# A change to a kernel

A Trainium2 kernel in raw Bass. Each change is traced through the code before it is run; then its result is given, and at the end why.

## The inputs

From the reference program:

~~~python
D_MODEL = 1024
BATCH = 1
SEQ = 512
DEPTH = 2
BRANCH_W = D_MODEL // 2
N_BRANCHES = 3
POOL_WINDOWS = (2, 4, 8, 16)
POOL_GROUPS = 4
POOL_GROUP_W = BRANCH_W // POOL_GROUPS
RET_HEADS = 4
RET_HEAD_DIM = BRANCH_W // RET_HEADS
RET_CHUNK = 128
ROPE_BASE = 10000.0
RWKV_HEAD_DIM = 64
RWKV_HEADS = BRANCH_W // RWKV_HEAD_DIM
RWKV_W_LORA = 64
RWKV_A_LORA = 64
RWKV_SHIFT_W = 3 * BRANCH_W + RWKV_W_LORA + RWKV_A_LORA
IN_SPLIT_SIZES = (BRANCH_W, BRANCH_W, BRANCH_W, BRANCH_W, BRANCH_W, BRANCH_W,
                  RWKV_SHIFT_W, BRANCH_W, N_BRANCHES * D_MODEL)
D_IN = sum(IN_SPLIT_SIZES)
NORM_EPS = 1e-6
RET_NORM_EPS = 1e-5
RWKV_NORM_EPS = 64e-5
DEPTH_2 = 1
HEAD_DIM = 64
N_HEADS_DIL = 8
N_HEADS_FOX = 8
D_DIL = N_HEADS_DIL * HEAD_DIM
D_FOX = N_HEADS_FOX * HEAD_DIM
D_MIX = D_DIL + D_FOX
D_IN_2 = 3 * D_DIL + 3 * D_FOX + N_HEADS_FOX
DILATED_BRANCHES = ((128, 1), (512, 4), (2048, 16))
SEG = 128
BLOCK_Q = 128
N_BUCKETS = 32
MAX_DISTANCE = 2048
def setup_inputs(seed=0):
    out = dict(first_inputs(seed))
    for name, value in second_inputs(seed + 1).items():
        if name != "x":
            out[name + "_2"] = value
    return out
def setup_inputs(seed=0):
    import zlib
    import numpy as np
    out = dict(_drawn_inputs(seed))
    spreads = {}
    factors = {'ret_norm_g': 3.015,
     'rwkv_w2': 4.266,
     'rwkv_a0': 3.454,
     'rwkv_ln_w': 3.297,
     'rwkv_ln_b': 8.0,
     'out_norm_dil_2': 3.667,
     'out_norm_fox_2': 2.961,
     'ffn_norm_2': 3.028,
     'b_router_group_2': 4.818,
     'b_router_expert_2': 8.0,
     'final_norm_2': 2.722}
    for name, (base, spread) in spreads.items():
        noise = np.random.default_rng([zlib.crc32(name.encode()), seed]).standard_normal(out[name].shape)
        drawn = base * np.exp(spread * noise) if base else spread * noise
        out[name] = __import__('jax').numpy.asarray(drawn.astype(out[name].dtype))
    for name, factor in factors.items():
        out[name] = (out[name] * factor).astype(out[name].dtype)
    return out
~~~

## The kernel

This version passes the check below. Parts that the changes do not touch are left out, as marked.

~~~python
import math
from contextlib import ExitStack
import numpy as np
import concourse.bass as bass
from concourse import mybir
F32 = mybir.dt.float32
FR = mybir.dt.float32r
I32 = mybir.dt.int32
ALU = mybir.AluOpType
ACT = mybir.ActivationFunctionType
AX_X = mybir.AxisListType.X
P = 128
T = 512
NT = T // P
# ... lines 15 to 17 left out
CW = W // P
LAYERS = 2
RET_H, RET_D = 4, 128
RW_H, RW_D = 8, 64
# ... lines 22 to 38 left out
GROUPS, PER_GROUP, TOP_K, FF = 4, 8, 2, 256
EXPERTS = GROUPS * PER_GROUP
ROUTE = GROUPS + EXPERTS
SLOT = 64
EXTRA = (T * TOP_K - TOP_K) // SLOT
TILES = EXPERTS + EXTRA
TIERS = -(-T // SLOT) - 1
# ... lines 46 to 48 left out
FIRST, LAYER_B = {}, 0
for _n, _w in [("r", CW), ("wl", 1), ("k", CW), ("lora", 1), ("v", CW), ("pu", CW), ("pg", CW), ("rg", CW), ("tg", CW), ("pool_w", 1),
               ("retq", CW), ("retk", CW), ("retv", CW), ("merge", KD // 2 * 9), ("wo", KD)]:
    FIRST[_n] = LAYER_B
    LAYER_B += _w
WHOLE = (FIRST["lora"], FIRST["pool_w"])
assert LAYER_B % RING == 0
ATT_B = 6 * CW + KD
ADA_BLK = KD * 2 * P
ADA_B = 3 * D // 256
SETUP_B = 2 * D // 256
ADA_PER = 4
_names = [("pool_scale", 4), ("ret_norm_g", 4), ("mu", 13), ("w0", 4), ("a0", 4),
          ("k_k", 4), ("k_a", 4), ("r_k", 4), ("ln_w", 4), ("ln_b", 4)]
PCOL, NPAR = {}, 0
for _n, _w in _names:
    PCOL[_n] = (NPAR, NPAR + _w)
    NPAR += _w
_names = [("c", 8), ("b_first", 16), ("norm_first", 8), ("stage", LAYERS * 32), ("final_g", 8), ("attn_norm", 8), ("out_norm", 8), ("ffn_norm", 8), ("w_f", KD * 8), ("w_route", KD * 36), ("b_route", ROUTE),
          ("b_forget", 1), ("rel", 8)]
GCOL, NGLOB = {}, 0
for _n, _w in _names:
    GCOL[_n] = (NGLOB, NGLOB + _w)
# ... lines 72 to 78 stand in the diff
    NCONST += _w
EARLY_CONST = CCOL["blk64"][0]
def constants():
    i = np.arange(P)
    row, col = i[:, None], i[None, :]
    out = np.zeros((P, NCONST), np.float32)
    def put(name, a):
        out[:, CCOL[name][0]:CCOL[name][1]] = a
    put("ident", np.eye(P))
    put("blk64", row // RW_D == col // RW_D)
    put("mean", np.full((P, P), 1.0 / D))
    put("ones", np.ones((P, P)))
    strict, incl = row < col, row <= col
    put("gram", np.concatenate([strict, incl, strict, incl], 1))
    put("lvl", ((row // SUB) % 2 == 1) & (col // SUB == row // SUB - 1))
    log_gamma = np.log1p(-(2.0 ** (-5.0 - np.arange(RET_H))))
    scale = RET_D ** -0.5
    put("ret_mask", np.concatenate([np.where(incl, np.exp(g * np.maximum(col - row, 0)), 0) * scale
                                    for g in log_gamma], 1))
    put("ret_q", np.concatenate([np.exp(g * (col + 1.0)) + 0 * row for g in log_gamma], 1))
    put("ret_k", np.stack([np.exp(g * (P - 1 - i)) * scale for g in log_gamma], 1))
    put("freq", (np.float32(10000.0) ** (-np.arange(64, dtype=np.float32) / np.float32(64)))[None, :])
    t = np.arange(16)
    put("inv_count", np.concatenate([1.0 / np.minimum(t + 1, w) for w in WINDOWS])[None, :])
    put("off", np.array([OFF, -OFF])[None, :])
    put("causal", np.where(col <= row, 0.0, NEG))
    put("iota", np.arange(SLOT)[None, :])
    put("rev", float(EXPERTS) - np.arange(EXPERTS)[None, :])
    put("eps", RMS_EPS)
    put("eps_sq", RMS_EPS ** 2)
# ... lines 109 to 114 stand in the diff
    d = np.maximum(dist, 0)
    exact = BUCKETS // 2
    log = np.log(np.maximum(d, 1).astype(np.float32) / np.float32(exact)) / np.float32(math.log(MAX_DISTANCE / exact))
    large = np.minimum(exact + (log * np.float32(BUCKETS - exact)).astype(np.int32), BUCKETS - 1)
    bucket = np.where(d < exact, d, large)
    count = sum(((dist >= 0) & (dist % r == 0) & (dist // r <= SEG)).astype(np.int32) for r in DILATIONS)
    out = np.zeros((BUCKETS + 1, DIL_ROW), np.float32)
    out[bucket, np.arange(DIL_ROW)] = dist >= 0
    out[BUCKETS] = np.where(count > 0, np.log(np.maximum(count, 1)), NEG)
    return out
def program(nc, ada, wstream, lparams, gparams, consts, distances, experts, last_norm, x_in, pos_in, out):
    with ExitStack() as ctx:
        one_pass = {}
        def sb(name, shape, dt=F32, split=False):
            tensor = ctx.enter_context(nc.sbuf_tensor(name, shape, dt))
            if split:
                one_pass[name] = nc.alloc_sbuf_tensor_at(name + "_r", shape, FR, offset=nc.sbuf_base - 4 * math.prod(shape[1:]))
# ... lines 132 to 139 left out
        def inc(ins, name, by=1):
            given[name] = given.get(name, 0) + by
            ins.then_inc(SEM[name], by)
# ... lines 143 to 149 left out
        slots = sb("slots", [P, 9, CW, T], split=True)
# ... lines 151 to 154 left out
        w_sb, u_sb = wu_sb[:, 0:T], wu_sb[:, T:2 * T]
        state = sb("state", [P, CW, P], split=True)
        rstd = sb("rstd", [P, T])
        rcol = sb("rcol", [P, 2 * NT])
        gains = sb("gains", [P, 2, KD])
        mods_mem = sb("mods_mem", [P, 2, 32])
        omm = sb("omm", [P, 13 + CW])
        e_end = sb("e_end", [P, CW, NT])
        c_act = sb("c_act", [P, KD])
        posi = sb("posi", [P, NT], I32)
        posf = sb("posf", [P, NT])
        cosT = sb("cosT", [P, NT, 64])
        sinT = sb("sinT", [P, NT, 64])
        hsum = sb("hsum", [P, 32])
        hvar = sb("hvar", [P, 32])
        tile_exp = sb("tile_exp", [P, EXTRA + 1], I32)
        tab_T = sb("tab_T", [P, TILES])
        y_idx = sb("y_idx", [P, TILES], I32)
# ... lines 173 to 178 stand in the diff
        dil_once = dram("dil_once", (DIL_H, DIL_ROW))
        dil_rows = dram("dil_rows", (DIL_H, P * DIL_ROW))
        h_rows_dram = dram("h_rows_dram", (T, D))
        y_tok_dram = dram("y_tok_dram", (TOP_K * T, D))
        banks = ctx.enter_context(nc.psum_tensor("banks", [P, 8, T], F32))
        def par(name, c=None):
            a, b = PCOL[name]
            return lpar[:, a:b] if c is None else lpar[:, a + c:a + c + 1]
        def glob(name, c=None):
            a, b = GCOL[name]
            return gpar[:, a:b] if c is None else gpar[:, a + c:a + c + 1]
        def con(name, c=None):
            a, b = CCOL[name]
            return cst[:, a:b] if c is None else cst[:, a + c:a + c + 1]
        ident = con("ident")
        both_gains, gain_roots = gains[:, 0, :], gains[:, 1, :]
# ... lines 195 to 199 left out
        def to_features(o, cols):
            for n in range(NT):
                mm = nc.tensor.matmul(o[:, n * P:n * P + P], cols[:, n:n + 1].broadcast_to([P, P]), ident, start=True, stop=True)
            return mm
        SL = [slots[:, i] for i in range(9)]
        R_, K_, X1, X2, X3, G_, V_, A_, KK = SL
        gm = gm_mem[:, :].rearrange("p (u k t) -> p u k t", u=8, k=4)
        zt, tt, pt = ztp[:, 0], ztp[:, 1], ztp[:, 2]
        corner = tt
        HALF = P // 2
        UPPER, LOWER = slice(0, HALF), slice(HALF, P)
        flat_x2 = X2.rearrange("p c t -> p (c t)")
        dg_part = pt.rearrange("p u t -> p (u t)").rearrange("p (n h j) -> p n h j", n=NT, h=RW_H)
        dg_rows = wu_sb[:, :].rearrange("p (i j) -> p i j", i=SUB)
        inv_rows = flat_x2[:, 0:SUB * SUB].rearrange("p (i j) -> p i j", i=SUB)
        inv_tmp = flat_x2[:, SUB * SUB:2 * SUB * SUB]
        inv_part = flat_x2[:, SUB * SUB:2 * SUB * SUB].rearrange("p (n h j) -> p n h j", n=NT, h=RW_H)
        b_tok, v_tok, k_tok, y_tok = (s.rearrange("p n f -> p n f") for s in (X1, G_, V_, X2))
        pool_u = gm_mem[:, 0:2048].rearrange("p (c t) -> p c t", c=CW)
        pool_gate = gm_mem[:, 2048:4096].rearrange("p (c t) -> p c t", c=CW)
# ... lines 220 to 225 stand in the diff
        rk_rot, qT, qdT = G_, R_, K_
        kT = gm_mem[:, 0:2048].rearrange("p (h t) -> p h t", h=RET_H)
        rot_tmp = [gm_mem[:, 2048 + 1024 * i:3072 + 1024 * i] for i in range(2)]
        k_tail, o_tok, br_ret, o_sq = X1, V_, X2, G_
        p_ret = [w_sb[:, :], u_sb[:, :]]
        sig_gate = slots[:, 6:9].rearrange("p s c t -> p (s c) t")
        mT = gm_mem[:, :].rearrange("p (c t) -> p c t", c=KD)
        ada_acc = [flat_ztp[:, 2048 + 256 * j:2304 + 256 * j] for j in range(ADA_PER)]
        m_hi = [K_[:, c, :] for c in range(CW)] + [flat_ztp[:, c * T:c * T + T] for c in range(CW)]
        branches, branches_hi = (br_pool, br_ret, br_rwkv), (R_, G_, X1)
        def products(w, x):
            return ((w[0], x[0]), (w[0], x[1]), (w[1], x[0]))
        jobs = []
        def job(name, drained, k):
            jobs.append((name, drained, k))
        for c in range(CW):
            job(f"r{c}", "mixed", 1 + c)
        job("wl", "mixed", 5)
        for c in range(CW):
            job(f"k{c}", "mixed", 6 + c)
        for c in range(CW):
            job(f"z{c}", "g_ready", 1 + c)
        for c in range(CW):
# ... lines 249 to 256 stand in the diff
            job(f"pg{c}", "pg_ready", 1 + c)
        for c in range(CW):
            job(f"bs{c}", "bonus_ready", 1 + c)
        for n in range(NT):
            for g in range(2):
                job(f"dg{n}{g}", "dg_ready", 1 + n)
        for i, what in enumerate("vbk"):
            for n in range(NT):
                job(f"t{what}{n}", "tok_ready", 1 + NT * i + n)
        for c in range(CW):
            job(f"rg{c}", "rg_ready", 1 + c)
        for c in range(CW):
            job(f"tg{c}", "retg_ready", 1 + c)
        for c in range(CW):
            job(f"py{c}", "pool_done", 1 + c)
        for n in range(NT):
            for h in range(RW_H):
# ... lines 274 to 338 left out
        chunk_used += [full_of(f"{w}{c}") for w in ("v", "pu", "pg", "rg", "tg") for c in range(CW)] + [full_of("py3")]
# ... lines 340 to 343 left out
            chunk_used += [full_of(f"b{cp}{i // 3}{i % 3}") for i in (1, 3, 5)]
        chunk_used += [full_of(f"wo{c}") for c in range(KD)]
        assert len(chunk_used) == LAYER_B
        split_count = lambda b: b + 1 - sum(w <= b for w in WHOLE)
        for s in range(RING):
            sem(f"wload{s}", 16 * LAYER_B // RING)
        for b in range(SETUP_B):
            sem(f"ada_loaded{b}")
        for name in ("x_loaded", "const_loaded", "glob_loaded", "pos_loaded", "dist_loaded", "dr_full", "dr_drained", "dr_stored", "dr_spread",
                     "first_step", "ada_summed", "first_mods", "first_sq", "first_sum", "first_root", "first_turn", "first_rstd", "first_spread", "gain_step", "gain_product", "const_rest", "a_high", "a_split"):
            sem(name)
        sem("c_ready")
        sem("rope_step")
        sem("rope_arg")
        sem("rope_ready")
        LAYER_SEMS = []
        for name, per in (("bank_full", NJ), ("params_loaded", 16), ("x_done", 8), ("adaload0", 16 * ADA_B // 2), ("adaload1", 16 * ADA_B // 2),
# ... lines 361 to 368 stand in the diff
                          ("x_kept", 16), ("x_back", 16), ("dg_ready", 4), ("dg_stored", 8 * NT * SUBS), ("dg_gathered", 16), ("inv_step", 2 * SUB - 1), ("inv_ready", 1),
                          ("inv_stored", 16),
                          ("inv_spread", 16 * SUBS), ("z_clear", 4), ("z_init", NT * SUBS),
                          ("gram_ready", 32), ("tinit_ready", 8), ("p_ready", 8 * NL),
                          ("t_ready", 8 * (NL - 1)), ("z_ready", 8 * NL), ("w_ready", 4), ("u_ready", 4), ("y_ready", 4),
                          ("s_added", 3), ("s_ready", 3), ("y_norm", 7), ("y_sqrt", 1), ("y_scaled", 4),
                          ("rwkv_done", 4), ("rg_ready", 4), ("ret_tok", 12), ("retg_ready", 4),
                          ("rot_step", 6), ("rot_ready", 2), ("qT_ready", 4), ("qd_ready", 4), ("kT_ready", 4),
                          ("ktail_ready", 1), ("pret_ready", 4), ("o_ready", 4), ("R_ready", 3), ("o_norm", 7),
                          ("o_sqrt", 1), ("ret_done", 4), ("gate_sig", 24), ("merged", 40),
                          ("w_high", LAYER_B - len(WHOLE)), ("w_split", LAYER_B - len(WHOLE)), ("quarter_used", 9), ("h_high", 8),
                          ("br_high", 3), ("br_split", 3), ("m_high", 8), ("m_split", 8)):
            sem(name, per, layer_ctx)
            LAYER_SEMS.append(name)
        def landed(engine, b, base=0):
            engine.wait_ge(SEM[f"wload{b % RING}"], base + 16 * (b // RING + 1))
            return wmem[:, b % RING]
# ... lines 386 to 451 left out
        def setup_scalar(act):
# ... lines 453 to 459 left out
            nc.scalar.activation(rstd[:, :], banks[:, 1], ACT.Sqrt, bias=con("eps")).then_inc(SEM["first_root"], 1)
            nc.scalar.activation(gain_roots, glob("final_g"), ACT.Square).then_inc(SEM["gain_step"], 1)
            act.wait_ge(SEM["gain_step"], 1)
            nc.scalar.activation(gain_roots, gain_roots, ACT.Sqrt, bias=con("eps")).then_inc(SEM["gain_step"], 1)
# ... lines 464 to 473 left out
        def setup_vector(dve):
# ... lines 475 to 502 left out
            for i, b in enumerate(BY_DVE):
                if i == 3:
                    dve.wait_ge(SEM["first_turn"], 1)
                    v.reciprocal(row_rstd, banks[:, 4, 0:NT]).then_inc(SEM["first_rstd"], 1)
# ... lines 507 to 520 left out
            mods = mods_mem[:, 0]
            v.tensor_tensor(mods[:, 8:24], banks[:, 0, 0:16], glob("b_first"), ALU.add).then_inc(SEM["first_mods"], 1)
            dve.wait_ge(SEM["first_mods"], 1)
            v.scalar_tensor_tensor(mods[:, 24:32], mods[:, 16:24], 1.0, glob("norm_first"), ALU.add, ALU.mult).then_inc(SEM["first_mods"], 1)
        def layer_sync(sp, L):
            def after(name, k):
                sp.wait_ge(SEM[name], L * PER[name] + k)
            def load_chunks(first, end):
                for b in range(first, end):
                    name, count = chunk_used[b]
                    after(name, count)
                    inc(sp.dma_start(wmem[:, b % RING], wstream[L * LAYER_B + b + RING]),
                        f"wload{b % RING}", 16)
            sub_rows = lambda k: slice(k * SUB, k * SUB + SUB)
            flat_x = xT[:, :, :].rearrange("p k t -> p (k t)")
            if L == 0:
                sp.wait_ge(SEM["x_loaded"], 16)
# ... lines 538 to 544 stand in the diff
                    inc(sp.dma_start(dg_dram[k, n:n + 2].rearrange("n h i j -> i (n h) j"),
                                     dg_part[sub_rows(k), n:n + 2].rearrange("i n h j -> i (n h) j")), "dg_stored", 16)
            after("dg_stored", 8 * NT * SUBS)
            inc(sp.dma_start(wu_sb[:, :], dg_dram.rearrange("k n h i j -> (k n h) (i j)")), "dg_gathered", 16)
            load_chunks(FIRST["rg"], FIRST["tg"] + 2)
            after("inv_ready", 1)
            inc(sp.dma_start(inv_dram.rearrange("k n h i j -> (k n h) (i j)"), flat_x2[:, 0:SUB * SUB]), "inv_stored", 16)
            after("inv_stored", 16)
            for k in range(SUBS):
                inc(sp.dma_start(inv_part[sub_rows(k)].rearrange("i n h j -> i (n h) j"),
                                 inv_dram[k].rearrange("n h i j -> i (n h) j")), "inv_spread", 16)
            def load_ada(j):
                inc(sp.dma_start(ada_sb[j % 2], ada[L * ADA_B + SETUP_B + j]),
                    f"adaload{j % 2}", 16)
            load_chunks(FIRST["tg"] + 2, FIRST["merge"] + 6)
            after("rwkv_done", CW)
            load_ada(0)
# ... lines 562 to 564 left out
            for cp in range(1, KD // 2):
                for j in range(ADA_PER):
                    block_j = ADA_PER * (cp - 1) + j
                    to = FIRST["merge"] + 9 * cp + (2, 3, 4, 6)[j]
                    load_chunks(at, to)
# ... lines 570 to 574 left out
            load_chunks(at, LAYER_B)
        def layer_tensor(pe, L):
            state_ = {"job": 0}
            def after(name, k=None):
                pe.wait_ge(SEM[name], L * PER[name] + (PER[name] if k is None else k))
            def open_bank(name):
                j = state_["job"]
                assert jobs[j][0] == name, (name, jobs[j])
                if j >= 8 or L > 0:
                    drained, k = jobs[j - 8][1:]
                    after(drained, k if j >= 8 else k - PER[drained])
                state_["job"] = j + 1
                return banks[:, (L * NJ + j) % 8]
            def full(mm):
                inc(mm, "bank_full")
# ... lines 590 to 638 left out
                for k in range(KD):
                    if c == 0:
                        after("h_ready", k + 1)
                    mm = nc.tensor.matmul(o[c], r(w_hi[:, k, :]), r(hT[:, k, :]), start=False, stop=(k == KD - 1))
                full(mm)
            for c in range(2, CW):
                feature_job(f"r{c}", FIRST["r"] + c)
            feature_job("wl", FIRST["wl"])
            project("k")
            lora = whole(FIRST["lora"])
            after("wl_tanh")
            for name, p0 in (("z", 0), ("a", 64)):
                for c in range(CW):
                    o = open_bank(f"{name}{c}")
                    full(nc.tensor.matmul(o, lora[p0:p0 + 64, c * P:c * P + P], w_sb[p0:p0 + 64, :],
                                          start=True, stop=True))
            project("v")
# ... lines 656 to 664 stand in the diff
            for c in range(CW):
                o = open_bank(f"bs{c}")
                full(nc.tensor.matmul(o, con("blk64"), X3[:, c, :], start=True, stop=True))
            after("ar_ready", 1)
            after("bk_ready", 1)
            for n in range(NT):
                o = [open_bank(f"dg{n}{e}") for e in range(2)]
                for c in range(CW):
                    for e in range(2):
                        half = slice(64 * e, 64 * e + 64)
                        mm = nc.tensor.matmul(o[e][:, c * P:c * P + P], A_[half, c, n * P:n * P + P],
                                              KK[half, c, n * P:n * P + P], start=True, stop=True)
                        if c == CW - 1:
                            full(mm)
            after("mixed")
            for n in range(NT):
                transposes(f"tv{n}", [V_[:, c, n * P:n * P + P] for c in range(CW)])
            for n in range(NT):
                transposes(f"tb{n}", [A_[:, c, n * P:n * P + P] for c in range(CW)])
# ... lines 684 to 686 left out
            project("rg")
# ... lines 688 to 694 left out
            for n in range(NT):
                t0 = n * P
                for h in range(RW_H):
                    o = open_bank(f"gram{n}{h}")
                    p0, c = 64 * (h % 2), h // 2
                    for i, (lhs, rhs) in enumerate(((A_, KK), (A_, R_), (K_, KK), (K_, R_))):
# ... lines 701 to 710 left out
                def value_part(o, k, last):
                    for h in range(RW_H):
                        cols = slice(h * 64, h * 64 + 64)
                        mm = nc.tensor.matmul(o[:, cols], gm[:, h, k, :], v_tok[:, n, cols],
                                              start=(n == 0 and h == 0), stop=(last and h == RW_H - 1), skip_group_check=True)
                    return mm
                for g in range(2):
                    if g == 1:
                        o_w = open_bank(f"w{n}")
                        if n > 0:
                            after("s_ready", n)
                            state_part(o_w, KK)
# ... lines 723 to 767 left out
                for h in range(RW_H):
# ... lines 769 to 780 left out
                for h in range(RW_H):
                    cols = slice(h * 64, h * 64 + 64)
                    mm = nc.tensor.matmul(o_y[:, cols], gm[:, h, 1, :], u_sb[:, cols],
                                          start=False, stop=(h == RW_H - 1), skip_group_check=True)
                full(mm)
                if n < NT - 1:
                    for c in range(CW):
                        cols = slice(c * P, c * P + P)
                        mm = nc.tensor.matmul(o_s[:, cols], b_tok[:, n, cols], u_sb[:, cols],
# ... lines 790 to 881 left out
        def layer_scalar(act, L):
            def after(name, k=None):
                act.wait_ge(SEM[name], L * PER[name] + (PER[name] if k is None else k))
            def bank(name):
                after("bank_full", FULL[name])
                return banks[:, (L * NJ + JOB[name]) % 8]
# ... lines 888 to 911 left out
            high(FIRST["wl"] + RING)
            after("mixed", 5)
            inc(nc.scalar.activation(w_sb[0:64, :], w_sb[0:64, :], ACT.Tanh), "wl_tanh")
            for i, (z, name) in enumerate(((K_, "k"), (V_, "v"))):
                for c in range(CW):
                    m = 5 + 4 * i + c
                    inc(nc.scalar.activation(z[:, c, :], bank(f"{name}{c}"), ACT.Copy, scale=omm[:, m:m + 1]),
                        "mix_scaled")
                    if (name, c) != ("k", CW - 1):
                        high(FIRST[name] + c + RING)
                if name == "k":
                    for c in range(CW):
                        inc(nc.scalar.activation(G_[:, c, :], bank(f"z{c}"), ACT.Sigmoid, bias=par("w0", c)), "g_ready")
                    high(FIRST["k"] + CW - 1 + RING)
                    for c in range(CW):
                        inc(nc.scalar.activation(A_[:, c, :], bank(f"a{c}"), ACT.Sigmoid, bias=par("a0", c)), "a_ready")
                    high(FIRST["lora"] + RING)
# ... lines 929 to 936 stand in the diff
            for c in range(CW):
                inc(nc.scalar.activation(pool_gate[:, c, :], bank(f"pg{c}"), ACT.Silu), "pg_ready")
                high(FIRST["pg"] + c + RING)
                if c == 1:
                    if L == 0:
                        act.wait_ge(SEM["const_rest"], 16)
                    after("g_sum")
                    nc.scalar.activation(e_end[:, :, :], X2[:, :, P - 1:T:P], ACT.Exp, scale=DECAY)
                    inc(nc.scalar.activation(X1[:, :, :], X2[:, :, :], ACT.Exp, scale=-DECAY, bias=con("off", 1)), "exp_minus")
                    after("g_prev")
                    inc(nc.scalar.activation(G_[:, :, :], G_[:, :, :], ACT.Exp, scale=DECAY, bias=con("off", 0)), "exp_prev")
                    after("exp_minus")
                    inc(nc.scalar.activation(X2[:, :, :], X2[:, :, :], ACT.Exp, scale=DECAY, bias=con("off", 0)), "exp_plus")
            for n in range(NT):
                o = [bank(f"dg{n}{e}") for e in range(2)]
                j = (L * NJ + JOB[f"dg{n}0"]) % 8
                for k in range(SUBS):
# ... lines 954 to 967 left out
            after("bonus_ready")
# ... lines 969 to 971 left out
            for c in range(CW):
                inc(nc.scalar.activation(rg_gate[:, c, :], bank(f"rg{c}"), ACT.Silu), "rg_ready")
                high(FIRST["rg"] + c + RING)
# ... lines 975 to 997 left out
            inc(nc.scalar.activation(hvar[:, :], hvar[:, :], ACT.Sqrt), "y_sqrt")
# ... lines 999 to 1010 left out
            inc(nc.scalar.activation(hvar[:, 0:16], hvar[:, 0:16], ACT.Sqrt), "o_sqrt")
# ... lines 1012 to 1045 left out
            if L + 1 < LAYERS:
                inc(nc.scalar.activation(row_rstd, bank("ss")[:, 0:NT], ACT.Sqrt, bias=con("eps")), "rms_sqrt")
                high(LAYER_B + RING - 1)
        def layer_vector(dve, L):
            v = nc.vector
            def after(name, k=None):
                dve.wait_ge(SEM[name], L * PER[name] + (PER[name] if k is None else k))
            def bank(name):
                after("bank_full", FULL[name])
                return banks[:, (L * NJ + JOB[name]) % 8]
            done = {}
            def step(ins, name):
                inc(ins, name)
                done[name] = done.get(name, 0) + 1
                after(name, done[name])
# ... lines 1061 to 1085 left out
                    "mixed")
            for c in range(CW):
                mix(R_[:, c, :], c, f"r{c}")
            mix(w_sb[:, :], 4, "wl")
            for c in range(CW):
                mix(K_[:, c, :], 5 + c, f"k{c}")
            after("mixed", 9)
            for c in range(CW):
                last = v.tensor_scalar(KK[:, c, :], K_[:, c, :], par("k_k", c), None, ALU.mult)
            inc(last, "kk_ready")
            after("kk_ready", 1)
            inc(v.tensor_tensor(X1[:, :, :], KK[:, :, :], KK[:, :, :], ALU.mult), "kk_ready")
            for c in range(CW):
                mix(V_[:, c, :], 9 + c, f"v{c}")
            after("ka_ready")
            step(v.tensor_tensor(K_[:, :, :], K_[:, :, :], X3[:, :, :], ALU.mult), "k_mod")
            for c in range(CW):
# ... lines 1103 to 1113 stand in the diff
                                                ALU.mult, ALU.add)
            step(last, "g_sum")
            inc(v.tensor_tensor(G_[:, :, :], X2[:, :, :], G_[:, :, :], ALU.subtract), "g_prev")
            after("exp_minus")
            inc(v.tensor_tensor(A_[:, :, :], A_[:, :, :], X1[:, :, :], ALU.mult), "bk_ready")
            after("exp_prev")
            inc(v.scalar_tensor_tensor(KK[:, :, :], KK[:, :, :], -1.0, G_[:, :, :], ALU.mult, ALU.mult), "ar_ready")
            inc(v.tensor_tensor(K_[:, :, :], K_[:, :, :], X1[:, :, :], ALU.mult), "bk_ready")
            after("exp_plus")
            inc(v.tensor_tensor(R_[:, :, :], R_[:, :, :], X2[:, :, :], ALU.mult), "ar_ready")
            after("mixed")
            for c in range(CW):
                inc(v.tensor_tensor(X3[:, c, :], bank(f"bs{c}"), V_[:, c, :], ALU.mult), "bonus_ready")
            if L == 0:
                dve.wait_ge(SEM["const_rest"], 16)
                dve.wait_ge(SEM["rope_ready"], 1)
            after("ar_ready")
# ... lines 1131 to 1133 left out
            for i in range(SUB - 1):
                rows, rest = i + 1, SUB - 1 - i
                tmp = inv_tmp[:, 0:rows * rest].rearrange("p (a j) -> p a j", a=rows)
                step(v.tensor_tensor(tmp, inv_rows[:, 0:rows, i:i + 1].broadcast_to([P, rows, rest]),
                                     dg_rows[:, i:i + 1, i + 1:SUB].broadcast_to([P, rows, rest]), ALU.mult), "inv_step")
# ... lines 1139 to 1148 left out
            for n in range(NT):
# ... lines 1150 to 1153 left out
                mask = con("lvl").unsqueeze(1).broadcast_to([P, 4, P])
# ... lines 1155 to 1180 left out
                inc(v.tensor_copy(u_sb[:, :], bank(f"u{n}")), "u_ready")
                if n < NT - 1:
# ... lines 1183 to 1188 left out
                    for c in range(CW):
                        last = v.scalar_tensor_tensor(state[:, c, :], state[:, c, :], e_end[:, c, n:n + 1], con("blk64"),
# ... lines 1191 to 1193 left out
            def head_norm(z, squares, heads, width, eps, name, sqrt_name):
# ... lines 1195 to 1197 left out
                wide = [a.unsqueeze(2).broadcast_to([P, heads, width]) for a in (mean, var)]
# ... lines 1199 to 1204 left out
                step(v.reciprocal(var, var), name)
                step(v.tensor_tensor(z3, z3, wide[1], ALU.mult), name)
            after("y_ready")
            head_norm(y_tok, G_, 32, RW_D, RW_EPS, "y_norm", "y_sqrt")
            for i, (raw, rot) in enumerate(((rq_raw, rq_rot), (rk_raw, rk_rot))):
# ... lines 1210 to 1213 left out
                cs, sn = (a[:, :, :].unsqueeze(2).broadcast_to([P, NT, RET_H, 64]) for a in (cosT, sinT))
# ... lines 1215 to 1222 left out
            for h in range(RET_H):
                o = bank(f"tq{h}").rearrange("p (n t) -> p n t", n=NT)
                after("qT_ready", h + 1)
                decay = con("ret_q")[:, h * P:h * P + P].unsqueeze(1).broadcast_to([P, NT, P])
# ... lines 1227 to 1284 left out
            for cp in range(KD // 2):
# ... lines 1286 to 1292 left out
                for cc in range(2):
                    c = 2 * cp + cc
                    for n in range(3):
# ... lines 1296 to 1298 left out
                        part = (mT[:, c, :], w_sb[:, :], u_sb[:, :])[n]
# ... lines 1300 to 1316 left out
            if L + 1 < LAYERS:
                after("rms_sqrt")
                inc(v.reciprocal(row_rstd, row_rstd), "rms_ready")
        def layer_gpsimd(pool, L):
            g = nc.gpsimd
            def after(name, k):
                pool.wait_ge(SEM[name], L * PER[name] + k)
# ... lines 1324 to 1330 left out
            def step(ins):
                inc(ins, "pool_step")
                count[0] += 1
                after("pool_step", count[0])
# ... lines 1335 to 1370 left out
            low(FIRST["pg"] + 2, FIRST["rg"])
# ... lines 1372 to 1376 left out
            low(FIRST["rg"], FIRST["rg"] + 2)
            window_sums(3)
            window_rest(3)
            low(FIRST["rg"] + 2, FIRST["tg"])
# ... lines 1381 to 1503 left out
        f_sb, f_tmp = w_sb[0:FOX_H, :], u_sb[0:FOX_H, :]
# ... lines 1505 to 1507 left out
        squares_2 = [flat_ztp[:, k * T:k * T + T] for k in range(6)] + [w_sb[:, :], u_sb[:, :]]
# ... lines 1509 to 1513 left out
        PAIRS = TOP_K * NT
# ... lines 1515 to 1523 left out
        best, top, rev_at = cut(NT, 1), cut(TOP_K, NT, 1), cut(TOP_K, NT, 1)
        hot, spread = cut(TOP_K, NT, EXPERTS), cut(TOP_K, NT, EXPERTS)
        chosen, ahead = cut(NT, EXPERTS), cut(NT, EXPERTS)
        over, extra, incl, jump = cut(EXPERTS, TIERS), cut(EXPERTS), cut(EXPERTS), cut(EXPERTS)
        over_at, rank_at, tier_at, pos_at, tile_at = cut(PAIRS, TIERS), cut(PAIRS, 1), cut(PAIRS, 1), cut(PAIRS, 1), cut(PAIRS, 1)
        odds, g_sum, wts, of_tile = cut(NT, 1), cut(NT, 1), cut(NT, TOP_K), cut(EXTRA + 1)
        assert taken[0] <= CW * T
        pos_hot = flat_ztp[:, 0:PAIRS * SLOT].rearrange("p (i s) -> p i s", i=PAIRS)
        tile_id = flat_ztp[:, PAIRS * SLOT:PAIRS * (SLOT + TILES)].rearrange("p (i s) -> p i s", i=PAIRS)
        ends = flat_ztp[:, PAIRS * (SLOT + TILES):PAIRS * (SLOT + TILES) + EXTRA * EXPERTS].rearrange("p (i e) -> p i e", e=EXPERTS)
        first_hot = flat_ztp[:, 3 * T:3 * T + NT * SLOT].rearrange("p (n s) -> p n s", n=NT)
        assert PAIRS * (SLOT + TILES) + EXTRA * EXPERTS <= 3 * T
        LOGIT_BANK, COUNT_BANK, TAB_BANK = 6, 7, 6
        rank_cols, count_cols = slice(32, 32 + EXPERTS), slice(32 + EXPERTS, 32 + 2 * EXPERTS)
        tab_cols = slice(256, 256 + TILES)
# ... lines 1539 to 1580 left out
        def rows_out(pool, y, idx):
            return pool.indirect_dma_start(out=y_tok_dram, out_offset=bass.IndirectOffsetOnAxis(ap=idx, axis=0), in_=y, in_offset=None,
                                           bounds_check=TOP_K * T - 1, oob_is_err=False)
# ... lines 1584 to 1606 left out
        back = [[back_mem[2 * n + k] for k in range(TOP_K)] for n in range(NT)]
# ... lines 1608 to 1614 left out
        with nc.Block() as block:
            @block.sync
            def _(sp):
# ... lines 1618 to 1621 left out
                sp.dma_start(dil_rows.rearrange("h (p y) -> h p y", y=DIL_ROW),
                             dil_once.unsqueeze(1).broadcast_to([DIL_H, P, DIL_ROW])).then_inc(SEM["dr_spread"], 16)
                for b in range(RING, OUT + RING):
# ... lines 1625 to 1630 left out
                    if b == CW + DIL_H + 1:
# ... lines 1632 to 1634 left out
                        sp.dma_start(gm_mem[:, :], negc_once.rearrange("h t -> (h t)").unsqueeze(0).broadcast_to([P, FOX_H * T])) \
# ... lines 1636 to 1673 left out
                def after(name, k):
                    pe.wait_ge(SEM[name], k)
                def open_bank(name):
                    j = at[0]
                    assert att_jobs[j][0] == name, (name, att_jobs[j])
                    if j >= RB:
                        after(*att_jobs[j - RB][1:])
                    at[0] = j + 1
                    return banks[:, j % RB]
                def full(mm):
                    mm.then_inc(SEM["att_full"], 1)
# ... lines 1685 to 1957 left out
            def _(act):
                def after(name, k):
                    act.wait_ge(SEM[name], k)
                def bank(name):
                    act.wait_ge(SEM["att_full"], FULL[name])
                    return banks[:, JOB[name] % RB]
# ... lines 1964 to 1982 left out
                nc.scalar.activation(row_rstd, bank("ss1")[:, 0:NT], ACT.Sqrt, bias=con("eps_sq")).then_inc(SEM["n_root"], 1)
# ... lines 1984 to 1991 left out
                for i, (z, what) in enumerate(((qd, "qd"), (kd, "kd"), (vd, "vd"), (qf, "qf"), (kf, "kf"), (vf, "vf"))):
# ... lines 1993 to 2000 left out
                    for c in range(CW):
# ... lines 2002 to 2018 left out
                        if (what, c) == ("qf", 1):
                            after("n_full", 2)
                            nc.scalar.activation(rcol[:, NT:2 * NT], banks[:, SUM_BANK, 0:NT], ACT.Sqrt, bias=con("eps")).then_inc(SEM["n_root"], 1)
                def token_squares(group):
# ... lines 2023 to 2025 left out
                    nc.scalar.activation(u_sb[:, :], o_tok[group // NT][:, group % NT, :], ACT.Square, scale=(DIL_H * HD) ** -0.5,
                                         accum_out=hvar[:, group:group + 1]).then_inc(SEM["o_sq"], 1)
                def tile_roots(first, end):
                    nc.scalar.activation(hvar[:, first:end], hvar[:, first:end], ACT.Sqrt, bias=con("eps")).then_inc(SEM["o_root"], 1)
# ... lines 2030 to 2067 left out
                nc.scalar.activation(rstd_tok, banks[:, COUNT_BANK, 0:NT], ACT.Sqrt, bias=con("eps")).then_inc(SEM["t_root"], 1)
# ... lines 2069 to 2161 left out
                for n in range(NT):
                    act.wait_ge(SEM["z_added"], TOP_K * (n + 1))
                    nc.scalar.activation(back[n][0], x_rows[:, n, :], ACT.Square, accum_out=z_var[:, n:n + 1]).then_inc(SEM["z_sq"], 1)
                    act.wait_ge(SEM["z_sq"], n + 1)
                    nc.scalar.activation(z_var[:, n:n + 1], z_var[:, n:n + 1], ACT.Sqrt, scale=1.0 / D, bias=con("eps")).then_inc(SEM["z_root"], 1)
            @block.vector
            def _(dve):
                v = nc.vector
                count = {}
                def after(name, k):
                    dve.wait_ge(SEM[name], k)
                def bank(name):
                    dve.wait_ge(SEM["att_full"], FULL[name])
                    return banks[:, JOB[name] % RB]
                def step(ins, name):
                    ins.then_inc(SEM[name], 1)
                    count[name] = count.get(name, 0) + 1
                    after(name, count[name])
# ... lines 2180 to 2182 left out
                def tile_rstd(first, end, k):
                    after("o_root", k)
                    v.reciprocal(hvar[:, first:end], hvar[:, first:end]).then_inc(SEM["o_rstd"], 1)
# ... lines 2186 to 2196 left out
                def gather(group):
# ... lines 2198 to 2201 left out
                    step(v.reciprocal(inv, inv), "o_step")
                    o = banks[:, 6 + group % 2].rearrange("p (h d) -> p h d", h=DIL_H)
                    step(v.tensor_tensor(o_tok[kind][:, tb, :].rearrange("p (h d) -> p h d", h=DIL_H), o,
                                         inv.unsqueeze(2).broadcast_to([P, DIL_H, HD]), ALU.mult), "o_step")
# ... lines 2206 to 2208 left out
                v.reciprocal(row_rstd, row_rstd).then_inc(SEM["n_mean"], 1)
# ... lines 2210 to 2229 left out
                v.reciprocal(rcol[:, NT:2 * NT], rcol[:, NT:2 * NT]).then_inc(SEM["n_mean"], 1)
# ... lines 2231 to 2277 left out
                v.reciprocal(rstd_tok, rstd_tok).then_inc(SEM["t_rstd"], 1)
# ... lines 2279 to 2283 left out
                every = lambda a, width: a.broadcast_to([P, NT, width])
                rowb = lambda a, m=NT: a.unsqueeze(1).broadcast_to([P, m, a.shape[-1]])
                pairs_of = lambda a: a.rearrange("p k n e -> p (k n) e")
                route_op(v.tensor_tensor(lg, banks[:, LOGIT_BANK, 0:NT * ROUTE].rearrange("p (n e) -> p n e", n=NT),
                                         rstd_tok.unsqueeze(2).broadcast_to([P, NT, ROUTE]), ALU.mult))
# ... lines 2289 to 2291 left out
                rev_g, rev_e = rowb(con("rev")[:, 0:GROUPS]), rowb(con("rev"))
# ... lines 2293 to 2298 left out
                route_op(v.scalar_tensor_tensor(em.rearrange("p n (g e) -> p n g e", g=GROUPS),
                                                g_off.unsqueeze(3).broadcast_to([P, NT, GROUPS, PER_GROUP]), -1e30,
                                                experts_.rearrange("p n (g e) -> p n g e", g=GROUPS), ALU.mult, ALU.add))
                for k in range(TOP_K):
# ... lines 2303 to 2319 left out
                beside(v.tensor_tensor(over, total.unsqueeze(2).broadcast_to([P, EXPERTS, TIERS]), rowb(con("tiers"), EXPERTS), ALU.is_gt))
                route_op(v.tensor_tensor(ahead, ahead, rowb(rank_in), ALU.add))
                beside(v.tensor_tensor(first_hot, rowb(con("iota")), ahead[:, :, 0:1].broadcast_to([P, NT, SLOT]), ALU.is_equal))
                beside(v.tensor_reduce(extra.unsqueeze(2), over, AX_X, ALU.add))
                route_op(v.tensor_tensor(spread, hot, ahead.unsqueeze(1).broadcast_to([P, TOP_K, NT, EXPERTS]), ALU.mult))
                v.tensor_tensor(first_hot, first_hot, chosen[:, :, 0:1].broadcast_to([P, NT, SLOT]), ALU.mult).then_inc(SEM["first_hot"], 1)
# ... lines 2326 to 2328 left out
                route_op(v.tensor_tensor(over_at, rank_at.broadcast_to([P, PAIRS, TIERS]), rowb(con("tiers"), PAIRS), ALU.is_ge))
                beside(v.tensor_tensor(spread, hot, jump.unsqueeze(1).unsqueeze(1).broadcast_to([P, TOP_K, NT, EXPERTS]), ALU.mult))
# ... lines 2331 to 2334 left out
                beside(v.tensor_tensor(pos_hot, rowb(con("iota"), PAIRS), pos_at.broadcast_to([P, PAIRS, SLOT]), ALU.is_equal))
# ... lines 2336 to 2339 left out
                route_op(v.tensor_tensor(tile_id, rowb(con("more"), PAIRS), tile_at.broadcast_to([P, PAIRS, TILES]), ALU.is_equal))
                v.tensor_tensor(tile_id, tile_id, con("ids").unsqueeze(2).broadcast_to([P, PAIRS, TILES]), ALU.mult).then_inc(SEM["places_ready"], 1)
# ... lines 2342 to 2349 left out
                route_op(v.tensor_tensor(ends, incl.unsqueeze(1).broadcast_to([P, EXTRA, EXPERTS]),
                                  con("iota")[:, 0:EXTRA].unsqueeze(2).broadcast_to([P, EXTRA, EXPERTS]), ALU.is_le))
                route_op(v.tensor_reduce(of_tile[:, 0:EXTRA].unsqueeze(2), ends, AX_X, ALU.add))
# ... lines 2353 to 2371 left out
                for e in range(EXPERTS):
# ... lines 2373 to 2386 left out
                    if e == 0:
# ... lines 2388 to 2390 left out
                        route_op(v.reciprocal(wts[:, :, 0:1], g_sum))
# ... lines 2392 to 2400 left out
                def again():
                    dve.wait_ge(SEM["again"], 16 * TOP_K * NT)
                further(dve, body, again)
                def added(n):
                    dve.wait_ge(SEM[f"gathered{n}"], 16 * TOP_K)
                    for k in range(TOP_K):
                        v.scalar_tensor_tensor(x_rows[:, n, :], back[n][k], wts[:, n, k:k + 1], x_rows[:, n, :], ALU.mult, ALU.add) \
                            .then_inc(SEM["z_added"], 1)
                        dve.wait_ge(SEM["z_added"], TOP_K * n + k + 1)
                def normed(n):
                    dve.wait_ge(SEM["z_root"], n + 1)
                    v.reciprocal(z_var[:, n:n + 1], z_var[:, n:n + 1]).then_inc(SEM["z_rstd"], 1)
# ... lines 2413 to 2425 left out
            def _(pool):
# ... lines 2427 to 2458 left out
                def again():
                    for n in range(NT):
                        pool.wait_ge(SEM[f"gathered{n}"], 16 * TOP_K)
                        for k in range(TOP_K):
# ... lines 2463 to 2467 left out
def pack(i):
# ... lines 2469 to 2481 left out
    for l in range(LAYERS):
        w_in = f("w_in")[l]
        o = dict(pu=0, pg=512, q=1024, k=1536, v=2048, tg=2560, r=3072, wl=3584, rk=3648, rv=4160, al=4672, rg=4736,
# ... lines 2485 to 2491 left out
        for name in ("rv", "pu", "pg", "rg", "tg"):
# ... lines 2493 to 2525 left out
    gpar += [col(f("final_g")), col(f("attn_norm_2")[0]), col(norms), col(f("ffn_norm_2")[0]),
            kcols(w2[:, 3072:3080]).reshape(P, KD * FOX_H), kcols(w_route).reshape(P, KD * ROUTE), np.broadcast_to(b_route, (P, ROUTE)),
# ... lines 2528 to 2531 left out
    return {
        "ada": np.stack(ada), "wstream": np.stack(stream), "lparams": np.stack(lpar), "gparams": np.concatenate(gpar, 1),
        "consts": constants(), "distances": distance_table(), "experts": experts,
        "last_norm": np.broadcast_to(f("final_norm_2")[None, :], (P, D)),
# ... lines 2536 to 2549 left out
~~~

## The check

Each version is built for the chip and then run in the instruction-level simulator with its race detector on. The run must end, and the outputs must be finite and agree with the reference within bounds. A version can fail by a data race, a semaphore race, a deadlock, NaN or inf, wrong values, a read of memory that it has not written, or a refusal by the build. The simulator fills memory that was never written with NaN and refuses most reads of bytes that still belong to an earlier tile.

## Change 1, to the kernel above

~~~diff
--- before.py
+++ after.py
@@ -72,7 +72,7 @@
     NGLOB += _w
 _names = [("mean", P), ("ones", P), ("freq", 64), ("eps", 1), ("eps_sq", 1), ("ident", P), ("blk64", P), ("gram", W), ("lvl", P),
           ("ret_mask", W), ("ret_q", W), ("ret_k", 4), ("inv_count", 64), ("off", 2), ("causal", P),
-          ("iota", SLOT), ("rev", EXPERTS), ("ids", TOP_K * NT), ("tiers", TIERS), ("more", TILES)]
+          ("iota", SLOT), ("rev", EXPERTS), ("ids", TOP_K * NT), ("tiers", TIERS), ("more", TILES), ("by_head", 2 * RW_H - 2)]
 CCOL, NCONST = {}, 0
 for _n, _w in _names:
     CCOL[_n] = (NCONST, NCONST + _w)
@@ -109,6 +109,7 @@
     put("ids", np.arange(TOP_K * NT)[None, :] * float(P) + i[:, None] - NOWHERE)
     put("tiers", float(SLOT) * np.arange(1, TIERS + 1)[None, :])
     put("more", np.arange(TILES)[None, :] - float(EXPERTS))
+    put("by_head", np.arange(2 * RW_H - 2)[None, :] == RW_H - 2 + i[:, None] // RW_D)
     return out
 def distance_table():
     dist = T - 1 - np.arange(DIL_ROW)
@@ -173,6 +174,7 @@
         t_idx = sb("t_idx", [P, TILES], I32)
         dram = lambda name, shape: nc.dram_tensor(name, shape, F32).ap()
         x_keep = dram("x_keep", (P, KD * T))
+        norm_dram = dram("norm_dram", (RW_H, T))
         dg_dram = dram("dg_dram", (SUBS, NT, RW_H, SUB, SUB))
         inv_dram = dram("inv_dram", (SUBS, NT, RW_H, SUB, SUB))
         negc_once = dram("negc_once", (FOX_H, T))
@@ -220,6 +222,7 @@
         br_rwkv = X3
         rg_gate, ret_gate = xT[:, 0:CW, :], xT[:, CW:KD, :]
         ada_sb = [a.rearrange("p k t -> p (k t)") for a in (rg_gate, ret_gate)]
+        key_norm = u_sb[0:RW_H, :]
         rq_raw, rk_raw, rv_tok = X1, V_, KK
         flat_ztp = ztp[:, :, :, :].rearrange("p a u t -> p (a u t)")
         rq_rot = flat_ztp[:, 0:2048].rearrange("p (n f) -> p n f", n=NT)
@@ -249,8 +252,7 @@
             job(f"a{c}", "a_ready", 1 + c)
         for c in range(CW):
             job(f"v{c}", "mixed", 10 + c)
-        for c in range(CW):
-            job(f"kss{c}", "kss_sqrt", 1 + c)
+        job("kss", "kss_sqrt", 1)
         for c in range(CW):
             job(f"pu{c}", "pu_ready", 1 + c)
         for c in range(CW):
@@ -361,8 +363,8 @@
                           ("ada_step", KD * ADA_B), ("mods_step", 4), ("omm_ready", 2), ("xsq_ready", 8), ("xsq_summed", 7),
                           ("rms_ready", 1), ("rms_sqrt", 1),
                           ("h_scaled", 8), ("h_ready", 8), ("mix_scaled", 13), ("mixed", 13), ("wl_tanh", 1),
-                          ("g_ready", 4), ("a_ready", 4), ("kk_ready", 2), ("ka_ready", 4), ("kss_sqrt", 4),
-                          ("k_mod", 1), ("rk_ready", 1), ("kk_unit", 2), ("bonus_ready", 4),
+                          ("g_ready", 4), ("a_ready", 4), ("kk_ready", 2), ("ka_ready", 4), ("kss_sqrt", 1),
+                          ("k_mod", 1), ("rk_ready", 1), ("kk_unit", 3), ("kn_stored", 16), ("kn_spread", 32), ("bonus_ready", 4),
                           ("pu_ready", 4), ("pg_ready", 4), ("pool_step", 2 + 4 + 10 + 4 * 3), ("pool_d", 4),
                           ("pool_done", 4), ("g_sum", 1), ("g_prev", 1), ("exp_prev", 1), ("exp_plus", 1),
                           ("exp_minus", 1), ("ar_ready", 2), ("bk_ready", 2), ("tok_ready", 12),
@@ -538,7 +540,14 @@
             else:
                 after("x_done", 0)
             inc(sp.dma_start(x_keep, flat_x), "x_kept", 16)
-            load_chunks(0, FIRST["rg"])
+            load_chunks(0, FIRST["pu"] + 1)
+            after("kk_unit", 2)
+            inc(sp.dma_start(norm_dram, key_norm), "kn_stored", 16)
+            after("kn_stored", 16)
+            for e in range(2):
+                inc(sp.dma_start(X1[RW_D * e:RW_D * e + RW_D, :, :],
+                                 norm_dram.rearrange("(c e) t -> e c t", e=2)[e].unsqueeze(0).broadcast_to([RW_D, CW, T])), "kn_spread", 16)
+            load_chunks(FIRST["pu"] + 1, FIRST["rg"])
             for n in range(0, NT, 2):
                 after("dg_ready", n + 2)
                 for k in range(SUBS):
@@ -656,9 +665,11 @@
             if L == 0:
                 pe.wait_ge(SEM["const_rest"], 16)
             after("kk_ready")
+            o = open_bank("kss")
             for c in range(CW):
-                o = open_bank(f"kss{c}")
-                full(nc.tensor.matmul(o, con("blk64"), X1[:, c, :], start=True, stop=True))
+                mm = nc.tensor.matmul(o[0:RW_H, :], con("by_head")[:, RW_H - 2 - 2 * c:2 * RW_H - 2 - 2 * c], X1[:, c, :],
+                                      start=(c == 0), stop=(c == CW - 1))
+            full(mm)
             project("pu")
             project("pg")
             after("rk_ready")
@@ -929,8 +940,7 @@
                     for c in range(CW):
                         after("a_ready", c + 1)
                         inc(nc.scalar.activation(X3[:, c, :], A_[:, c, :], ACT.Identity, scale=par("k_a", c), bias=omm[:, 13 + c:14 + c]), "ka_ready")
-            for c in range(CW):
-                inc(nc.scalar.activation(X2[:, c, :], bank(f"kss{c}"), ACT.Sqrt), "kss_sqrt")
+            inc(nc.scalar.activation(key_norm, bank("kss")[0:RW_H, :], ACT.Sqrt), "kss_sqrt")
             for c in range(CW):
                 inc(nc.scalar.activation(pool_u[:, c, :], bank(f"pu{c}"), ACT.Copy), "pu_ready")
                 high(FIRST["pu"] + c + RING)
@@ -1103,11 +1113,14 @@
                 last = v.scalar_tensor_tensor(X3[:, c, :], R_[:, c, :], par("r_k", c), K_[:, c, :], ALU.mult, ALU.mult)
             inc(last, "rk_ready")
             after("kss_sqrt")
-            step(v.reciprocal(X2[:, :, :], X2[:, :, :]), "kk_unit")
-            step(v.scalar_tensor_tensor(KK[:, :, :], X2[:, :, :], 1e12, KK[:, :, :], ALU.min, ALU.mult), "kk_unit")
-            v.tensor_tensor(A_[:, :, :], A_[:, :, :], KK[:, :, :], ALU.mult)
+            step(v.reciprocal(key_norm, key_norm), "kk_unit")
+            inc(v.tensor_scalar(key_norm, key_norm, 1e12, None, ALU.min), "kk_unit")
             after("g_ready")
             for c in range(CW):
+                if c == CW - 1:
+                    after("kn_spread")
+                    step(v.tensor_tensor(KK[:, :, :], X1[:, :, :], KK[:, :, :], ALU.mult), "kk_unit")
+                    v.tensor_tensor(A_[:, :, :], A_[:, :, :], KK[:, :, :], ALU.mult)
                 for n in range(NT):
                     t0 = n * P
                     last = v.tensor_tensor_scan(X2[:, c, t0:t0 + P], con("ones"), G_[:, c, t0:t0 + P], 0.0,
~~~

### Trace

1. Hunks in order.
 - Constants: `("by_head", 2 * RW_H - 2)` is appended, 14 columns of `cst`, filled by `put("by_head", ...)`.
 - DRAM: `norm_dram`, (8, 512).
 - Alias: `key_norm = u_sb[0:RW_H, :]`, 8 partitions by 512.
 - Jobs: four `kss{c}` become one `kss`, drained by `kss_sqrt` 1.
 - Semaphores: `kss_sqrt` per 1, `kk_unit` per 3, new `kn_stored` 16 and `kn_spread` 32.
 - Sync queue: `load_chunks` is split at `FIRST["pu"] + 1`, with one store and two broadcast loads into `X1` between.
 - Tensor queue: four accumulating matmuls into `o[0:8, :]`.
 - Scalar queue: one Sqrt into `key_norm`.
 - Vector queue: reciprocal and min on `key_norm`, then the `KK` and `A_` products moved inside the scan loop at `c == CW - 1`.

2. Does `by_head` route heads properly? Row i has its one at column 6 + i // 64. For c = 0 the slice is 6:14, so local column m = i // 64, heads 0 and 1. For c = 1 it is 4:12, m = 2 + i // 64. For c = 3 it is 0:8, m = 6 or 7. All slices are 8 wide and inside 14. The put compares (1,14) with (128,1), giving (128,14). The column lies after `blk64`, so it is in the later constants, and `pe.wait_ge(SEM["const_rest"], 16)` stands in front of the matmuls in layer 0.

3. Is the accumulation legal? `start=(c == 0)`, `stop=(c == CW - 1)`: one group, one bank, 512 fp32 columns, output partitions 0 to 7. The first matmul clears its bank and quadrant and the other three add. `full(mm)` sits on the fourth; the Trainium skill's TensorE page says matmuls complete in program order, so the increment covers all four. Each column sums 64 squares of one head, the same sum that `blk64` repeated on every row.

4. Do bank numbers and drains still agree? `open_bank`, `JOB` and `FULL` follow the one `jobs` list. Jobs before `pu0`: 4 r, 1 wl, 4 k, 4 z, 4 a, 4 v, 1 kss = 22. `pu0` is job 22, waiting on job 14, `a1`, as `a_ready` 2. `bs0` is job 30, waiting on `pu0`. `dg00` moves from 37 to 34. The scalar code computes `j = (L * NJ + JOB[...]) % 8` for the dg banks; the lines that use j are left out. Nothing printed fixes the parity, so no conclusion is drawn there.

5. Can the sync queue block a producer? It loads up to b = `FIRST["pu"]`, waiting for that chunk's use at `pu0`, which PE reaches after `kss`. It then waits `kk_unit` at L*3 + 2. DVE supplies increments 1 and 2 after `kss_sqrt`, before any `kn_spread` wait. Sync stores, waits 16, loads twice, and DVE passes at 32. No wait in that circle needs a chunk load beyond `FIRST["pu"] + RING`, as `kss` and its Sqrt precede those. The circle is open.

6. Are the DMA bytes ordered? `norm_dram` is written after `kk_unit` reaches 2; increments 1 and 2 are reciprocal and min, and increment 3 cannot come before since DVE must first see `kn_spread`. The loads follow `after("kn_stored", 16)`. `norm_dram.rearrange("(c e) t -> e c t", e=2)[e]` gives row 2c + e, matching step 2, broadcast over 64 partitions into `X1[64e:64e+64]`. The old reader of `X1` is the kss matmuls, complete before `kss_sqrt`. Both loads count into one semaphore, but only the full 32 is awaited. The next writer of `X1`, the `exp_minus` activation, waits for `g_sum`, which comes after the DVE read.

7. Is `u_sb` free? The visible uses in this stretch put the tanh input in `w_sb`. The later `dg_gathered` into `wu_sb` comes after `kn_stored` on the same sync queue. Uses inside the omitted lines cannot be judged.

8. Now the DVE waits. The helper is:
 `inc(ins, name)`, `done[name] = done.get(name, 0) + 1`, `after(name, done[name])`.
 Only `step` raises `done`; plain `inc` does not. Layer 0, by hand:
 - `step(v.reciprocal(key_norm, key_norm), "kk_unit")`: increment 1, done 1, waits for 1. Correct.
 - `inc(v.tensor_scalar(key_norm, ..., ALU.min), "kk_unit")`: increment 2, done stays 1.
 - at c = 3, `after("kn_spread")` for 32. Sync issued those loads only after `kk_unit` was 2, so the semaphore holds 2 here.
 - `step(v.tensor_tensor(KK, X1, KK, ALU.mult), "kk_unit")`: increment 3, done becomes 2, the wait is for 2.

9. Is that wait of any use? The value was already 2 before the `KK` product was issued, so it passes at once. The next instruction is `v.tensor_tensor(A_[:, :, :], A_[:, :, :], KK[:, :, :], ALU.mult)`, which reads the whole of `KK` just being written. In the old code both instructions were steps, done reached 2 with increment 2, and the wait held for the product. In layer 1 the wait is L*3 + 2 = 5 while increment 3 makes 6, the same slip.

10. Does queue order on VectorE close it? The Trainium skill's VectorE page says that the flush after an instruction does not make a same-engine read-after-write safe without a semaphore, and that the tail of a just-written tile was read stale. No other instruction or wait stands between the two. The surrounding code puts a wait in each such place, for instance `after("kk_ready", 1)` before squaring `KK`. So the read of `KK` is unordered with its write on every schedule.

11. Remaining places. The `A_` product has no increment, but its next DVE reader, the `bk_ready` multiply, comes after `step(last, "g_sum")` from later instructions on the in-order queue. `X2` is now written only by the scans, after `kss_sqrt`, where the Sqrt used to write it. The min on `key_norm` reads after a true wait of 1. Sqrt reads PSUM partitions 0 to 7 and writes SBUF, which is legal.

12. Weighing. Sums, shapes, DMA order and queue waits hold up where printed; the dg bank parity and `u_sb` in omitted lines are unseen. The certain fault is the `step` wait that counts one short because of the plain `inc`, leaving `A_ * KK` unordered after the `KK` product. Both accesses are to the same SBUF bytes. The wait itself is not ambiguous between increments, as 1 and 2 are long past, so a data race on `KK` is the expected first failure.

Verdict before the run: it fails with a data race (chance of passing: 7 in 100).

### Result

The version failed with a data race.

~~~text
RaceCondition: Single-core race (core 0)
READ(slots) without proper synchronization with prior op WRITE(slots) which is DVE instruction #119, but this READ is only synchronized with DVE instructions through #106.
Prior Instruction I-8486 : DVE TensorTensor wait:S[kn_spread]>=32 out=[dt.float32@slots_set+16384:[[18432, 128], [1, 2048]]] in=[dt.float32@slots_set+4096:[[18432, 128], [1, 2048]], dt.float32@slots_set+16384:[[18432, 128], [1, 2048]]] op=AluOpType.mult  update:S[kk_unit]++1
Current Instruction I-8488 : DVE TensorTensor wait:S[kk_unit]>=2 out=[dt.float32@slots_set+14336:[[18432, 128], [1, 2048]]] in=[dt.float32@slots_set+14336:[[18432, 128], [1, 2048]], dt.float32@slots_set+16384:[[18432, 128], [1, 2048]]] op=AluOpType.mult 
~~~

## Trying a fix

Steps 8 and 9 found this fault. I-8486 is the `KK` product and DVE instruction #119; I-8488 is the `A_` product, whose `S[kk_unit]>=2` is the short wait. Making the min a `step` raises the product's own wait to 3, as `layer_sync` needs both increments anyway.

~~~diff
--- before.py
+++ after.py
@@ -1115,5 +1115,5 @@
             after("kss_sqrt")
             step(v.reciprocal(key_norm, key_norm), "kk_unit")
-            inc(v.tensor_scalar(key_norm, key_norm, 1e12, None, ALU.min), "kk_unit")
+            step(v.tensor_scalar(key_norm, key_norm, 1e12, None, ALU.min), "kk_unit")
             after("g_ready")
             for c in range(CW):
~~~

`done` now reaches 3 at the `KK` product, so the wait is for 3 in layer 0 and 6 in layer 1, matching the declared 3 per layer. The added wait for 2 follows its own increment and cannot block. The risk left is a fault that the race hid: dg bank wrapping with three jobs fewer, or another use of `u_sb` in left-out lines. Neither seems likely. Chance of passing: 85 in 100.

The patched version passed the check.

The run confirms that the one changed line removes the race; the patched version was not run on a chip. It is a cure: the `A_` product now waits for the `KK` product itself. It also makes the first scan wait for the min, an order that this race does not need. By the same count, keeping the plain `inc` and adding `after("kk_unit", 3)` before the `A_` product would mend it without that; this form was not run. The forecast's doubts on `dg` banks and `u_sb` rest on left-out lines.

## Why change 1 failed

The deciding rule is in the code: `step` waits for its own count in `done`, which a plain `inc` does not raise, so mixing the two on one semaphore makes a later `step` wait for too little. Before the change both writers ahead of the `A_` product were steps, and the second one's wait covered the `KK` product.

Chip effect was not run. The Trainium skill's VectorE page says the flush does not make a same-engine read-after-write safe, but its stale reads were a `[P,1]` operand and a read of a tile's tail.

The trace in hindsight. The forecast was right, by the true cause; steps 8 and 9 decided it.

Step 10 is false in "No other instruction or wait stands between the two": the wait for `kk_unit` 2 stands between them, as step 9 had said; it is merely already met.

Steps 4 and 7 left doubts on omitted lines, the parity of the `dg` banks and other uses of `u_sb`. The patched version leaves both as the change made them and passed, so the check found no fault there; that is no word about the chip. The job counts 22, 30 and 34 recount correctly. Step 11 is too wide in "`X2` is now written only by the scans": the printed `exp_plus` activation also writes `X2`, after the scans. No second fault showed.

To carry over. Where a helper derives its wait from its own count of increments, check every change that mixes it with plain increments on the same semaphore: recount semaphore value and wait value instruction by instruction, and see whether the wait was already met before the producer was issued.
